# A change to a kernel

A Trainium2 kernel in Tile for eight cores. Each change is traced through the code before it is run; then its result is given, and at the end why.

## The inputs

From the reference program:

~~~python
D_MODEL = 1024
BATCH = 1
SEQ = 512
DEPTH = 1
N_MEM = 256
A_HEADS = 8
A_HEAD_DIM = 64
A_WIDTH = A_HEADS * A_HEAD_DIM
IDX_HEADS = 8
IDX_DIM = 64
TOPK_MAX = 256
Q_BLOCK = 128
CONV_WIDTH = 512
CONV_K = 3
X_HEADS = 4
X_HEAD_DIM = D_MODEL // X_HEADS
D_FF = 2816
ROPE_THETA = 10000.0
EPS = 1e-6
SPLITS = (A_WIDTH, A_HEAD_DIM, A_HEAD_DIM, IDX_HEADS * IDX_DIM, IDX_DIM, IDX_HEADS,
          CONV_WIDTH, CONV_WIDTH, CONV_WIDTH, D_MODEL, D_MODEL)
IN_WIDTH = (A_WIDTH + 2 * A_HEAD_DIM + IDX_HEADS * IDX_DIM + IDX_DIM + IDX_HEADS
            + 3 * CONV_WIDTH + 2 * D_MODEL)
kernel_name = "hybrid_dsa_shortconv_gated_block"
_drawn_inputs = setup_float32
def setup_float32(seed: int = 0) -> dict:
    key = jax.random.key(0)
    ks = iter(jax.random.split(key, 32))
    def w(shape, fan_in):
        return jax.random.normal(next(ks), (DEPTH,) + shape, jnp.float32) * fan_in ** -0.5
    def gain(n):
        return 1.0 + 0.05 * jax.random.normal(next(ks), (DEPTH, n), jnp.float32)
    x = jax.random.normal(next(ks), (BATCH, SEQ, D_MODEL), jnp.float32)
    mem = jax.random.normal(next(ks), (BATCH, N_MEM, D_MODEL), jnp.float32)
    return {
        "x": x,
        "mem": mem,
        "ffn1_pre_g": gain(D_MODEL),
        "ffn1_post_g": gain(D_MODEL),
        "ffn1_w1": w((D_MODEL, D_FF), D_MODEL),
        "ffn1_w3": w((D_MODEL, D_FF), D_MODEL),
        "ffn1_w2": w((D_FF, D_MODEL), D_FF),
        "mix_pre_g": gain(D_MODEL),
        "mix_post_g": gain(D_MODEL),
        "w_in": w((D_MODEL, IN_WIDTH), D_MODEL),
        "conv_w": w((CONV_K, CONV_WIDTH), CONV_K),
        "w_a_out": w((A_WIDTH, D_MODEL), A_WIDTH),
        "w_b_out": w((CONV_WIDTH, D_MODEL), CONV_WIDTH),
        "w_out": w((D_MODEL, D_MODEL), D_MODEL),
        "mem_g": gain(D_MODEL),
        "xattn_pre_g": gain(D_MODEL),
        "xattn_post_g": gain(D_MODEL),
        "xattn_w_q": w((D_MODEL, D_MODEL), D_MODEL),
        "xattn_w_kv": w((D_MODEL, 2 * D_MODEL), D_MODEL),
        "xattn_w_o": w((D_MODEL, D_MODEL), D_MODEL),
        "ffn2_pre_g": gain(D_MODEL),
        "ffn2_post_g": gain(D_MODEL),
        "ffn2_w1": w((D_MODEL, D_FF), D_MODEL),
        "ffn2_w3": w((D_MODEL, D_FF), D_MODEL),
        "ffn2_w2": w((D_FF, D_MODEL), D_FF),
    }
def setup_float32(seed=0):
    import zlib
    import numpy as np
    out = dict(_drawn_inputs(seed))
    spreads = {}
    factors = {'ffn2_pre_g': 3.087, 'ffn2_post_g': 4.123}
    for name, (base, spread) in spreads.items():
        noise = np.random.default_rng([zlib.crc32(name.encode()), seed]).standard_normal(out[name].shape)
        drawn = base * np.exp(spread * noise) if base else spread * noise
        out[name] = __import__('jax').numpy.asarray(drawn.astype(out[name].dtype))
    for name, factor in factors.items():
        out[name] = (out[name] * factor).astype(out[name].dtype)
    return out
def setup_inputs():
    return {k: jnp.asarray(v).astype(jnp.bfloat16) for k, v in setup_float32(0).items()}
~~~

## The kernel

This version passes the check below. Parts that the changes do not touch are left out, as marked.

~~~python
import numpy as np
import ml_dtypes
from concourse import mybir
import concourse.bass as bass
BF = mybir.dt.bfloat16
F32 = mybir.dt.float32
A = mybir.AluOpType
ACTF = mybir.ActivationFunctionType
AX = mybir.AxisListType
P = 128
T = 512
D = 1024
TOK = 64
# ... lines 14 to 20 stand in the diff
        "x": (None, m, None),
        "ffn1_w1": (None, None, m),
        "ffn1_w3": (None, None, m),
        "ffn1_w2": (None, m, None),
# ... lines 25 to 28 left out
def _tables():
    p = np.arange(P)
    ident = np.eye(P, dtype=np.float32)
    dup = (p[:, None] % 64 == p[None, :] % 64).astype(np.float32)
# ... lines 33 to 49 left out
def kernel(tc, ins, outs):
    nc = tc.nc
    V, S, G, PE = nc.vector, nc.scalar, nc.gpsimd, nc.tensor
# ... lines 53 to 56 left out
    groups = [list(range(8))]
    pid = nc.sync.partition_id()
    with tc.sbuf_pool(name="keep", bufs=1) as kp, tc.sbuf_pool(name="work", bufs=2) as wp, tc.psum_pool(name="ps", bufs=7) as pp, tc.psum_pool(name="pw", bufs=1) as pwp, tc.manual_schedule():
        def ps(name):
            t = pp.tile([P, 512], F32, tag="ps", name=name)
            return t
        def load(out, in_):
            nc.sync.dma_start(out=out, in_=in_)
        def pieces(w, src, rows, cols, gates=()):
            n = -(-cols // 712)
            c = -(-cols // n)
            for k in range(rows):
                for row, g in gates:
                    if row == k:
                        S.copy(w[0:1, k, 0:1], g)
                for j in range(0, cols, c):
                    load(w[:, k, j:min(j + c, cols)], src[:, k, j:min(j + c, cols)])
        wps = pwp.tile([P, 512], F32, name="wps")
        def warm(n):
            for _ in range(n):
                PE.matmul(wps[:], lhsT=ident, rhs=cb[:], start=True, stop=True)
        def v3(ap):
            return ap.rearrange("p (k t) -> p k t", t=TOK)
        def fl(t):
            return t[:].rearrange("p k t -> p (k t)")
        def bt(r, n=8):
            return r[:].unsqueeze(1).to_broadcast([P, n, TOK])
        def bg(g, n=8):
            return g.unsqueeze(2).to_broadcast([P, n, TOK])
        def small(nm, n=1, dt=F32):
            return wp.tile([P, n], dt, tag=nm, name=nm)
        B0 = kp.tile([P, 4096], BF, name="B0")
        B1 = kp.tile([P, 4096], BF, name="B1")
        B2 = kp.tile([P, 4096], BF, name="B2")
        def halves(b):
            return [b[:, i * 2048:(i + 1) * 2048].rearrange("p (r f) -> p r f", r=8) for i in range(2)]
        def quarters(b):
            return [b[:, i * 1024:(i + 1) * 1024].rearrange("p (r f) -> p r f", r=8) for i in range(4)]
# ... lines 95 to 100 stand in the diff
        gnames = ["mem_g", "ffn1_post_g", "mix_pre_g", "mix_post_g", "xattn_pre_g", "xattn_post_g", "ffn2_pre_g", "ffn2_post_g"]
        xo = kp.tile([TOK, D], BF, name="xo")
        load(xo[:], ins["x"][0])
        cb = kp.tile([P, 512], BF, name="cb")
        load(cb[:], cb_d[:, :])
        ident, dup, swap, ones = (cb[:, i * P:(i + 1) * P] for i in range(4))
        gv1 = kp.tile([8, P], BF, name="gv1")
        load(gv1[:], ins["ffn1_pre_g"][0, :].rearrange("(o p) -> o p", p=P))
# ... lines 109 to 118 left out
        def ffn_w2(n):
            w2 = kp.tile([P, 3, D], BF, tag="w2", name=n + "w2")
            s2 = ins[n + "_w2"][0]
            pieces(w2, s2[0:256, :].rearrange("(o p) f -> p o f", p=P), 2, D)
            for j in range(2):
                load(w2[0:96, 2, j * 512:(j + 1) * 512], s2[256:352, j * 512:(j + 1) * 512])
            return w2
        f1w13 = ffn_w13("ffn1")
        eps_t = kp.tile([P, 2], F32, name="eps_t")
# ... lines 128 to 137 stand in the diff
                inc = cc.remote_dma_broadcast_einops(dst, src, remote_sem=s, repeat="R p f -> S p R f")
                cc.wait_inc(s, inc, acquire=[dst])
            def alltoall(dst, src):
                s = sems.pop(0)
                inc = cc.remote_dma_broadcast_einops(dst, src, remote_sem=s, rearrange="R p S f -> S p R f")
                cc.wait_inc(s, inc, acquire=[dst])
            g1p = ps("g1p")
# ... lines 145 to 149 left out
            rr = kp.tile([P, TOK], F32, name="rr")
# ... lines 151 to 154 left out
            for i in range(2):
                up = ps("up")
                for k in range(4):
                    PE.matmul(up[:, k * TOK:(k + 1) * TOK], lhsT=xo[:, (i * 4 + k) * P:(i * 4 + k + 1) * P], rhs=ident[0:TOK, 0:TOK], start=True, stop=True)
                ups.append(up)
                if i == 0:
                    PE.matmul(g1p[:, 0:8], lhsT=gv1[:, :], rhs=ident[0:8, 0:8], start=True, stop=True)
                    V.tensor_copy(g1T[:], g1p[:, 0:8])
                sl = slice(4 * i, 4 * i + 4)
                V.tensor_tensor(u1[:, sl, :], v3(up[:, 0:256]), bg(g1T[:, sl], 4), A.mult)
                allgather(u1_r[i], u1[:, sl, :].rearrange("p k t -> p (k t)"))
                S.activation(xsq[:, sl, :], v3(up[:, 0:256]), ACTF.Square)
# ... lines 167 to 175 stand in the diff
            for i in range(2):
                V.tensor_copy(xT[:, 4 * i:4 * i + 4, :], v3(ups[i][:, 0:256]))
            R_all = rr_r[:].rearrange("p r f -> p (r f)")
            warm(4)
            for i, n in enumerate(gnames):
                S.dma_start(out=gv[i * 8:(i + 1) * 8, :], in_=ins[n][0, :].rearrange("(o p) -> o p", p=P))
            S.dma_start(out=gv[64:76, :], in_=ins["conv_w"][0].rearrange("k (c p) -> (k c) p", p=P))
            def wload(name, lo, hi, rows=8, tag=None, gates=()):
                w = kp.tile([P, rows, hi - lo], BF, tag=tag or f"{name}_{lo}", name=f"{name}_{lo}")
                pieces(w, ins[name][0][:, lo:hi].rearrange("(o p) f -> p o f", p=P), rows, hi - lo, gates)
                return w
            memt = [kp.tile([P, D], BF, tag=f"mem{i}", name=f"mem{i}") for i in range(2)]
            for i in range(2):
                for j in range(2):
                    load(memt[i][:, j * 512:(j + 1) * 512], ins["mem"][0, i * P:(i + 1) * P, j * 512:(j + 1) * 512])
            f1w2 = ffn_w2("ffn1")
# ... lines 192 to 200 stand in the diff
            msz = (128, 128, 96)
            CH = ((0, 2), (2, 2), (4, 2), (6, 1), (7, 1))
            def ffn_a(rhs, w13, nm, mid=None):
                w1, w3 = w13
# ... lines 205 to 216 left out
                for k, m, wi in order2:
                    mm(k, m, wi)
                    if (k, wi) == (7, 1):
                        sl = wp.tile([P, T], F32, tag="w2k", bufs=4, name=nm + "silu")
                        h = kp.tile([P, T], BF, tag=f"hid{m}", name=f"{nm}hid{m}")
                        n = msz[m]
                        for q in range(2 if m == 2 else 1):
                            cs = slice(q * 256, q * 256 + 256) if m == 2 else slice(0, 512)
                            V.tensor_tensor(sl[0:n, cs], acc[m, 0][0:n, cs], R_all[0:n, cs], A.mult)
                            S.activation(sl[0:n, cs], sl[0:n, cs], ACTF.Silu)
                        for q in range(2 if m == 2 else 1):
# ... lines 228 to 234 stand in the diff
            def rv1(c):
                d0, n = CH[c]
                return B1[:, d0 * 512:(d0 + n) * 512].rearrange("p (r f) -> p r f", r=8)
            def ffn_b(hid, w2, c):
# ... lines 239 to 241 left out
                else:
                    if c == 3:
                        fs3.append(kp.tile([P, 2, 8, 1, TOK], BF, tag="fs3", name="f1fs3"))
# ... lines 245 to 249 left out
                src = [p_[:].rearrange("p (r t) -> p r t", t=TOK) for p_ in po]
# ... lines 251 to 258 left out
            def post_eps(hss, nm):
                E = kp.tile([P, TOK], F32, tag="E", name=nm)
                V.tensor_scalar(E[:], hss[:], EPS / D, EPS * EPS, A.mult, A.add)
                return E
            class Norm:
                def __init__(self, nm, g1, scale, eps, hb, Sx, g2, E=None):
# ... lines 265 to 269 left out
                    if g2:
                        self.tg = kp.tile([P, 8, TOK], BF, tag="tg_", bufs=1, name=nm + "tg")
                        self.st12 = ps(nm + "st12")
                    self.st0 = ps(nm + "st0")
                def chunk(self, c, F):
                    nm, (d0, n) = self.nm, CH[c]
                    sl = slice(d0, d0 + n)
# ... lines 277 to 280 left out
                    if self.g2:
                        pr = wp.tile([P, 2, 2, TOK], BF, tag="pr", bufs=4, name=nm + "pr")
                        V.tensor_tensor(pr[:, 0:n, 0, :], self.tt[:, sl, :], self.hb[:, sl, :], A.mult)
                        V.tensor_tensor(pr[:, 0:n, 1, :], self.tt[:, sl, :], self.tt[:, sl, :], A.mult)
                        G.tensor_tensor(self.tg[:, sl, :], self.tt[:, sl, :], bg(gcol(self.g2)[:, sl], n), A.mult)
                    self.parts.append((sq, pr))
                def stats(self, c):
                    sq, pr = self.parts[c]
                    n, last = CH[c][1], len(CH) - 1
                    for i in range(n):
                        PE.matmul(self.st0[:, 0:TOK], lhsT=ones, rhs=sq[:, i, :], start=(c == 0 and i == 0), stop=(c == last))
                    if self.g2:
# ... lines 293 to 311 stand in the diff
                        V.tensor_tensor(hg[:, sl], self.tg[:, sl], bt(rb, 4), A.mult)
                        V.tensor_tensor(hg[:, sl], hg[:, sl], xg[:, sl], A.add)
                        if ready:
                            ready(i, hg)
                    a = small("na", TOK)
                    V.tensor_tensor(a[:], self.st12[:, TOK:2 * TOK], r[:], A.mult)
                    V.scalar_tensor_tensor(a[:], self.st12[:, 0:TOK], 2.0, a[:], A.mult, A.add)
                    V.tensor_tensor(a[:], a[:], r[:], A.mult)
                    hss = kp.tile([P, TOK], F32, tag="hss", bufs=2, name=nm + "hss")
                    V.tensor_tensor(hss[:], a[:], self.Sx[:], A.add)
# ... lines 322 to 329 stand in the diff
                    m = kp.tile([P, 8, TOK], F32, tag="fs0", name=nm + "m")
                    G.tensor_tensor(m[:], self.tt[:], bt(r), A.mult)
                    h = kp.tile([P, 8, TOK], F32, tag="h", bufs=2, name=nm + "h")
                    G.tensor_tensor(h[:], m[:], hf[:], A.add)
                    return h
            def next_in(h, gname, nm):
                hb = kp.tile([P, 8, TOK], BF, tag="hb", bufs=2, name=nm + "hb")
                G.tensor_copy(hb[:], h[:])
# ... lines 338 to 348 left out
            mss = kp.tile([P, 4], F32, name="mss")
# ... lines 350 to 356 left out
            wk5t = kp.tile([P, 5, NDT, 128], BF, tag="wk5", name="wk5t")
            wk5 = [wk5t[:, i] for i in range(5)]
# ... lines 359 to 378 left out
            def mem_transpose(k2):
                pt = ps("mpt")
                for k in range(2):
                    for i in range(2):
                        PE.matmul(pt[:, k * 256 + i * P:k * 256 + (i + 1) * P], lhsT=memt[i][:, (k2 * 2 + k) * P:(k2 * 2 + k + 1) * P], rhs=mdg[:, i, :], start=True, stop=True)
                mts.append((k2, pt))
            ffn_b(hid, f1w2, 0)
            mem_stats(0)
# ... lines 387 to 397 stand in the diff
            reds = {}
            def fc(c):
                d0, n = CH[c]
                red = ps("red")
                rv = rv1(c)
                for s in range(8):
                    PE.matmul(red[:, 0:n * TOK], lhsT=ident, rhs=rv[:, s, :], start=(s == 0), stop=(s == 7))
                N1.chunk(c, red[:, 0:n * TOK])
            ffn_b(hid, f1w2, 3)
            ffn_b(hid, f1w2, 4)
            wk_run(2)
# ... lines 409 to 416 stand in the diff
            fc(2)
            N1.stats(1)
            warm(1)
            fc(3)
            N1.stats(2)
            warm(1)
            fc(4)
            N1.stats(3)
            N1.stats(4)
            mem_transpose(0)
            mem_transpose(1)
# ... lines 428 to 434 stand in the diff
                    PE.matmul(pt[0:m, c0:c0 + TOK], lhsT=w[:, k, col:col + m], rhs=x[:, k, :], start=(k == 0), stop=(k == NDT - 1))
            kp5 = ps("kp5")
            for j in range(5):
                proj(kp5, j * TOK, wk5[j], 0, P, hg)
            cr = kp.tile([P, TOK], F32, name="cr")
            sr = kp.tile([P, TOK], F32, name="sr")
            V.tensor_tensor(cr[:], core_t[:, 0:64], r2[:], A.mult)
            V.tensor_tensor(sr[:], core_t[:, 64:128], r2[:], A.mult)
# ... lines 443 to 446 left out
            V.tensor_tensor(ka[:], k5[:, 0:2, :], bt(cr, 2), A.mult)
            V.tensor_tensor(kb[:], k5[:, 2:4, :], bt(sr, 2), A.mult)
            V.tensor_tensor(kvx[:, 0:2, :], ka[:], kb[:], A.add)
            V.tensor_tensor(kvx[:, 2, :], k5[:, 4, :], r2[:], A.mult)
# ... lines 451 to 460 stand in the diff
            for t in range(4):
                proj(qp, t * TOK, w_kq, 128 + t * P, P, hg)
            S.copy(qraw[:, 0:4, :], v3(qp[:, 0:256]))
            mem_evac()
            for k in range(0, 8, 4):
                G.tensor_tensor(mT[:, k:k + 4], mT[:, k:k + 4], gcol("mem_g")[:, k:k + 4].unsqueeze(2).to_broadcast([P, 4, 256]), A.mult)
            wip = ps("wip")
            for k in range(NDT):
                PE.matmul(wip[0:TOK, 0:8], lhsT=hg[:, k, :], rhs=w_kq[:, k, 704:712], start=(k == 0), stop=(k == NDT - 1))
            wcol = kp.tile([P, 4], F32, name="wcol")
            for half in range(2):
                V.tensor_copy(wcol[half * 64:(half + 1) * 64, :].rearrange("p (a b) -> p a b", b=2),
                              wip[0:TOK, 0:8].rearrange("p (b h a) -> p h a b", b=2, h=2)[:, half])
# ... lines 474 to 493 stand in the diff
            for j, (b, t0) in enumerate(JS):
                rp = ps("rp")
                PE.matmul(rp[:], lhsT=qT[b:b + 64, t0:t0 + 2, :], rhs=kvx_r[b:b + 64, :, 64:128], start=True, stop=True)
                rps.append(rp)
            warm(1)
            for j in range(4):
                rl = wp.tile([P, T], BF, tag="rl", bufs=3, name="rl")
                if j % 2 == 0:
                    S.activation(rl[:], rps[j][:], ACTF.Relu)
# ... lines 503 to 508 stand in the diff
                    fill.append(lambda k=k: PE.matmul(pt[:, c0:c0 + TOK], lhsT=w[:, k, col:col + P], rhs=x[:, k, :], start=(k == 0), stop=(k == nk - 1)))
# ... lines 510 to 549 stand in the diff
                G.tensor_tensor(hs[:, :, 0:2], hs[:, :, 0:2], hs[:, :, 2:4], A.add)
                G.tensor_tensor(cext[:, :, 0:2], hs[:, :, 0].rearrange("p (a b) -> p a b", b=2), hs[:, :, 1].rearrange("p (a b) -> p a b", b=2), A.add)
                cwv = gT[:, 64:76]
                z = kp.tile([P, 4, TOK], F32, tag="xq", name="z")
                zt = kp.tile([P, 4, TOK], F32, tag="hid0", name="zt")
                def cw(j):
                    return cwv[:, j * 4:(j + 1) * 4].unsqueeze(2).to_broadcast([P, 4, TOK])
                G.tensor_tensor(z[:], cext[:, :, 0:TOK], cw(0), A.mult)
                G.tensor_tensor(zt[:], cext[:, :, 1:TOK + 1], cw(1), A.mult)
                G.tensor_tensor(z[:], z[:], zt[:], A.add)
# ... lines 560 to 623 stand in the diff
            V.max(m8[:], zz[:])
            oh = small("oh", 8)
            thr = small("thr")
            V.tensor_scalar(oh[:], io8[:], cu[:], None, A.is_equal)
            j8 = small("j8", 8)
            V.tensor_tensor_reduce(j8[:], oh[:], m8[:], 1.0, 0.0, A.mult, A.add, thr[:])
            V.tensor_tensor(thr[:], thr[:], lo[:], A.max)
            mb = kp.tile([P, T], BF, name="mb")
            V.tensor_scalar(mb[:], sh[:], thr[:], -1e30, A.is_lt, A.mult)
# ... lines 633 to 641 left out
            for j, (b, t0) in enumerate(JS):
                lp = ps("lp")
                PE.matmul(lp[:], lhsT=qT[b:b + 64, 4 + t0:6 + t0, :], rhs=kvx_r[b:b + 64, :, 0:64], start=True, stop=True)
                lps.append(lp)
            mkp = ps("mkp")
            for k in range(NDT):
                PE.matmul(mkp[:, 0:256], lhsT=wkv[:, 0, k, :], rhs=mT[:, k, :], start=(k == 0), stop=(k == NDT - 1))
            for mt in range(2):
                for k in range(NDT):
                    PE.matmul(mkp[:, 256 + mt * P:256 + (mt + 1) * P], lhsT=mT[:, k, mt * P:(mt + 1) * P], rhs=wkv[:, 1, k, :], start=(k == 0), stop=(k == NDT - 1))
            ybp = ps("ybp")
            for t in range(8):
# ... lines 654 to 660 stand in the diff
                mx = small(f"mx{j}")
                V.tensor_tensor_reduce(ml[:], lps[j][:], mb[:], -0.125, 3e38, A.add, A.min, mx[:])
                pe = wp.tile([P, T], BF, tag="rl", bufs=3, name="pe")
                sm = small(f"sm{j}")
                S.activation(pe[:], ml[:], ACTF.Exp, bias=mx[:], scale=-1.0, accum_out=sm[:])
                pes.append(pe)
                sms.append(sm)
            def norm_t(j):
                V.reciprocal(sms[j][:], sms[j][:])
# ... lines 670 to 692 left out
            tps.append(norm_t(3))
# ... lines 694 to 696 left out
            pv(2)
            pv(3)
            oT = kp.tile([P, 4, TOK], BF, tag="oT", name="oT")
# ... lines 700 to 710 stand in the diff
                yap = ps("yap")
                for t in range(4):
# ... lines 713 to 719 stand in the diff
                    pt = ps(nm)
                    for i in range(n):
                        for k in range(NDT):
                            PE.matmul(pt[:, i * TOK:(i + 1) * TOK], lhsT=w[:, k, (d0 + i) * P:(d0 + i + 1) * P], rhs=rhs[:, k, :], start=(k == 0), stop=(k == NDT - 1))
                    N.chunk(c, pt[:, 0:n * TOK])
                    if c:
                        N.stats(c - 1)
                N.stats(len(CH) - 1)
                warm(nwarm)
# ... lines 729 to 735 stand in the diff
            xqp = [ps(f"xqp{i}") for i in range(2)]
            for k0 in (0, 4):
                for i in range(2):
                    for t in range(4):
                        for k in range(k0, k0 + 4):
                            PE.matmul(xqp[i][:, t * TOK:(t + 1) * TOK], lhsT=w_xq[:, k, (4 * i + t) * P:(4 * i + t + 1) * P], rhs=ug[:, k, :], start=(t == 0 and k == 0), stop=(t == 3 and k == NDT - 1))
            for i in range(2):
                V.tensor_tensor(xq[:, 4 * i:4 * i + 4], v3(xqp[i][:, 0:256]), bt(r4, 4), A.mult)
            xls = []
            for i in range(2):
                xl = ps("xl")
                for hh in range(2):
                    o, h = 64 * hh, 2 * i + hh
                    for e in range(2):
                        PE.matmul(xl[o:o + 64, 0:256], lhsT=xq[:, 2 * h + e, :], rhs=mkv_r[:, 2 * h + e, 0:256], start=(e == 0), stop=(e == 1))
                xls.append(xl)
# ... lines 752 to 765 stand in the diff
                V.tensor_scalar(xdg[:, i, :], ident, xsm[:, i:i + 1], None, A.mult)
                xtp = ps("xtp")
                for mt in range(2):
                    PE.matmul(xtp[:, mt * P:(mt + 1) * P], lhsT=xpe[:, i, mt * P:(mt + 1) * P], rhs=xdg[:, i, :], start=True, stop=True)
                xtps.append(xtp[:, 0:256].rearrange("p (a b) -> p a b", b=P))
            V.tensor_copy(xpT[:, 0:2, :], xtps[0])
            S.copy(xpT[:, 2:4, :], xtps[1])
            xoa = kp.tile([P, 8, TOK], BF, tag="mA", name="xoa")
            for i in range(2):
                xop2 = ps("xop2")
                for r in range(4):
                    for mt in range(2):
                        PE.matmul(xop2[:, r * TOK:(r + 1) * TOK], lhsT=mkv_r[:, 4 * i + r, 256 + mt * P:256 + (mt + 1) * P], rhs=xpT[:, 2 * i + mt, (r // 2) * 64:(r // 2) * 64 + 64], start=(mt == 0), stop=(mt == 1))
                if i == 0:
                    V.tensor_copy(xoa[:, 0:4], v3(xop2[:, 0:256]))
                else:
                    S.copy(xoa[:, 4:8], v3(xop2[:, 0:256]))
            warm(1)
# ... lines 784 to 790 stand in the diff
            E2 = post_eps(hss3, "E2")
            g4 = gcol("ffn2_post_g")
            fin_r = halves(B0)
            H = 32
# ... lines 795 to 799 left out
            def up_b(a, c, mid=None):
# ... lines 801 to 816 left out
                else:
                    for i in range(2):
# ... lines 819 to 822 left out
                        src = po[:].rearrange("p (e r t) -> p r e t", e=2, t=H)
# ... lines 824 to 830 left out
            def red_b(a, c):
# ... lines 832 to 836 left out
                S.activation(sq[:], F, ACTF.Square)
                V.scalar_tensor_tensor(tt4[:, a, 4 * c:4 * c + 4, :], F, 0.5, g4[:, 4 * c:4 * c + 4].unsqueeze(2).to_broadcast([P, 4, H]), A.mult, A.mult)
                parts[a, c] = sq
            def stat_b(a, c):
                if c == 0:
                    sts[a] = ps(f"n4st{a}")
                for i in range(4):
                    PE.matmul(sts[a][:, 0:H], lhsT=ones, rhs=parts[a, c][:, i, :], start=(c == 0 and i == 0), stop=(c == 1 and i == 3))
# ... lines 845 to 852 stand in the diff
            def fin_b(a):
                fp = ps("fp")
                for g in range(4):
                    for i in range(2):
                        PE.matmul(fp[g * H:(g + 1) * H, i * P:(i + 1) * P], lhsT=h4b[:, a, 2 * g + i, :], rhs=ident, start=True, stop=True, tile_position=(0, g * H))
                fin_s = kp.tile([P, 256], BF, tag=("oT", "yb")[a], name="fin_s")
                V.tensor_copy(fin_s[:], fp[:, 0:256])
                allgather(fin_r[a], fin_s[:])
# ... lines 861 to 877 left out
~~~

## The check

Each version is built for the chip and then run in the instruction-level simulator with its race detector on. The run must end, and the outputs must be finite and agree with the reference within bounds. A version can fail by a data race, a semaphore race, a deadlock, NaN or inf, wrong values, a read of memory that it has not written, or a refusal by the build. The simulator fills memory that was never written with NaN and refuses most reads of bytes that still belong to an earlier tile. Tile gives a tile its slot at its first write; tiles of one tag take their slots in the order in which the code first writes them, while other ready work may be reordered; a deadlock over slots is found when the kernel is built.

## Change 1, to the kernel above

~~~diff
--- before.py
+++ after.py
@@ -14,7 +14,8 @@
 NDT = 8
 FF = 352
 EPS = 1e-6
-NIT = 5
+NIT = 4
+RSQ = ACTF.Abs_reciprocal_sqrt
 def input_shard_spec():
     m = ("core_a", "core_b", "hbm")
     return {
@@ -95,6 +96,8 @@
         u1_r, u2_r = halves(B0), halves(B1)
         rvA, rvB = quarters(B1), quarters(B2)
         mkv_r = B2[:].rearrange("p (r f) -> p r f", r=8)
+        u_r = B0[:].rearrange("p (r f) -> p r f", r=8)
+        g_r = kp.tile([P, 8, 2, TOK], BF, name="g_r")
         kvx_r = kp.tile([P, 8, 192], BF, name="kvx_r")
         rr_r = kp.tile([P, 8, TOK], F32, name="rr_r")
         halo_r = kp.tile([P, 8, 8], BF, name="halo_r")
@@ -128,10 +131,10 @@
         V.memset(eps_t[:, 0:1], EPS)
         V.memset(eps_t[:, 1:2], 4 * EPS)
         dm = kp.tile([P, 2], F32, name="dm")
-        def preload(func, after):
-            S.activation(dm[0:1, 0:1], after, func, scale=0.0)
-        preload(ACTF.Sqrt, eps_t[0:1, 0:1])
-        with tc.collective(replica_groups=groups, shared_outs=[B0[:], B1[:], B2[:], kvx_r[:], halo_r[:], rr_r[:]], sems=21) as cc:
+        def preload(func):
+            S.activation(dm[0:1, 0:1], eps_t[0:1, 0:1], func)
+        preload(RSQ)
+        with tc.collective(replica_groups=groups, shared_outs=[B0[:], B1[:], B2[:], g_r[:], kvx_r[:], halo_r[:], rr_r[:]], sems=23) as cc:
             sems = list(cc.sems)
             def allgather(dst, src):
                 s = sems.pop(0)
@@ -167,9 +170,8 @@
             sxp = ps("sxp")
             for k in range(NDT):
                 PE.matmul(sxp[:, 0:TOK], lhsT=ones, rhs=xsq[:, k, :], start=(k == 0), stop=(k == NDT - 1))
-            S.activation(rr[:], sxp[:, 0:TOK], ACTF.Sqrt, bias=eps_t[:, 0:1], scale=1.0 / D)
-            preload(ACTF.Silu, rr[0:1, 0:1])
-            V.reciprocal(rr[:], rr[:])
+            S.activation(rr[:], sxp[:, 0:TOK], RSQ, bias=eps_t[:, 0:1], scale=1.0 / D)
+            preload(ACTF.Silu)
             allgather(rr_r[:], rr[:])
             Sx = kp.tile([P, TOK], F32, tag="hss", bufs=2, name="Sx")
             V.tensor_copy(Sx[:], sxp[:, 0:TOK])
@@ -192,9 +194,13 @@
             w_kq = wload("w_in", 512, 1224)
             core_t = kp.tile([P, 136], F32, name="core_t")
             load(core_t[:], core_d[bass.ds(pid, 1), :, :].rearrange("o p f -> (o p) f"))
-            w_qa = wload("w_in", 0, 512)
+            w_qc = kp.tile([P, 2, 8, 512], BF, tag="w_16k", name="w_qc")
+            w_qa, w_cb = w_qc[:, 0], w_qc[:, 1]
+            pieces(w_qa, ins["w_in"][0][:, 0:512].rearrange("(o p) f -> p o f", p=P), 8, 512)
             mask_t = kp.tile([P, T], BF, name="mask_t")
             load(mask_t[:], mask_d[bass.ds(pid, 1), :, :].rearrange("o p f -> (o p) f"))
+            mask_b = kp.tile([P, T], BF, name="mask_b")
+            G.tensor_scalar(mask_b[:], mask_t[:], -4.0, None, A.add)
             w_cv = kp.tile([P, 8, 1024], BF, tag="w_in_1736", name="w_in_1736")
             s_cv = ins["w_in"][0][:, 1736:2760].rearrange("(o p) f -> p o f", p=P)
             pieces(w_cv, s_cv, 4, 1024)
@@ -228,7 +234,7 @@
                             cs = slice(q * 256, q * 256 + 256) if m == 2 else slice(0, 512)
                             V.tensor_tensor(h[0:n, cs], sl[0:n, cs], acc[m, 1][0:n, cs], A.mult)
                         hid.append(h)
-                preload(ACTF.Sqrt, sl[0:1, 0:1])
+                preload(RSQ)
                 return hid
             f1fs = {}
             fs3 = []
@@ -293,19 +299,19 @@
                         for i in range(n):
                             PE.matmul(self.st12[:, 0:2 * TOK], lhsT=ones, rhs=pr[:, i, :, :], start=(c == 0 and i == 0), stop=(c == last))
                 def rstd(self):
+                    rb = small("nrb", TOK, BF)
                     r = kp.tile([P, TOK], F32, tag="rstd", bufs=2, name=self.nm + "r")
+                    src, b, sc_ = self.st0[:, 0:TOK], eps_t[:, self.eps:self.eps + 1], 1.0 / D
                     if self.E is not None:
-                        V.scalar_tensor_tensor(r[:], self.st0[:, 0:TOK], 1.0 / D, self.E[:], A.mult, A.add)
-                        S.activation(r[:], r[:], ACTF.Sqrt)
-                    else:
-                        S.activation(r[:], self.st0[:, 0:TOK], ACTF.Sqrt, bias=eps_t[:, self.eps:self.eps + 1], scale=1.0 / D)
-                    V.reciprocal(r[:], r[:])
-                    return r
+                        var = small("nvar", TOK)
+                        V.scalar_tensor_tensor(var[:], src, sc_, self.E[:], A.mult, A.add)
+                        src, b, sc_ = var[:], 0.0, 1.0
+                    S.activation(rb[:], src, RSQ, bias=b, scale=sc_)
+                    S.activation(r[:], src, RSQ, bias=b, scale=sc_)
+                    return rb, r
                 def finish(self, xg, ready=None, mid=None):
                     nm = self.nm
-                    r = self.rstd()
-                    rb = small("nrb", TOK, BF)
-                    V.tensor_copy(rb[:], r[:])
+                    rb, r = self.rstd()
                     hg = kp.tile([P, 8, TOK], BF, tag="hg", bufs=1, name=nm + "hg")
                     for i in range(2):
                         sl = slice(4 * i, 4 * i + 4)
@@ -322,8 +328,7 @@
                     if mid:
                         mid()
                     r2 = kp.tile([P, TOK], F32, tag="rstd2", bufs=2, name=nm + "r2")
-                    S.activation(r2[:], hss[:], ACTF.Sqrt, bias=eps_t[:, 0:1], scale=1.0 / D)
-                    V.reciprocal(r2[:], r2[:])
+                    S.activation(r2[:], hss[:], RSQ, bias=eps_t[:, 0:1], scale=1.0 / D)
                     return hg, r2, r, hss
                 def residual(self, r, hf):
                     nm = self.nm
@@ -387,11 +392,10 @@
             wk_run(4)
             ffn_b(hid, f1w2, 1)
             mem_stats(1)
-            S.activation(mss[:, 2:4], mss[:, 0:2], ACTF.Sqrt, bias=eps_t[:, 0:1], scale=1.0 / D)
+            S.activation(mss[:, 2:4], mss[:, 0:2], RSQ, bias=eps_t[:, 0:1], scale=1.0 / D)
             wk_run(5)
             ffn_b(hid, f1w2, 2)
             wk_run(3)
-            V.reciprocal(mss[:, 2:4], mss[:, 2:4])
             for i in range(2):
                 V.tensor_scalar(mdg[:, i, :], ident, mss[:, 2 + i:3 + i], None, A.mult)
             N1 = Norm("n1", "ffn1_post_g", 0.5, 0, xT, Sx, "mix_pre_g", post_eps(Sx, "E1"))
@@ -409,8 +413,7 @@
             fc(0)
             S.copy(w_cv[0:1, 4, 0:1], f1fs[4][0:1, 4, 0, 0:1])
             pieces(w_cv[:, 4:8], s_cv[:, 4:8], 4, 1024)
-            w_cb = wload("w_in", 1224, 1736)
-            w_g = [wload("w_in", 2760, 3784)]
+            pieces(w_cb, ins["w_in"][0][:, 1224:1736].rearrange("(o p) f -> p o f", p=P), 8, 512)
             fc(1)
             N1.stats(0)
             warm(1)
@@ -428,7 +431,7 @@
             mem_transpose(2)
             warm(2)
             hg, r2, r1, hss1 = N1.finish(xs["xg"], None, mem_evac)
-            preload(ACTF.Exp, r2[0:1, 0:1])
+            preload(ACTF.Exp)
             mem_transpose(3)
             def proj(pt, c0, w, col, m, x):
                 for k in range(NDT):
@@ -451,10 +454,14 @@
             allgather(kvx_r[:], fl(kvx))
             u = kp.tile([P, 8, TOK], BF, tag="u", name="u")
             G.tensor_tensor(u[:], hg[:], bt(r2), A.mult)
+            allgather(u_r, fl(u))
+            w_g = kp.tile([P, 8, 256], BF, name="w_g")
+            for k in range(0, 8, 2):
+                load(w_g[:, k:k + 2], ins["w_in"][0, k * P:(k + 2) * P, bass.ds(pid * 256 + 2760, 256)].rearrange("(o p) f -> p o f", p=P))
+            w_bo = wload("w_b_out", 0, D, rows=4, tag="wk5")
             for i in range(2):
                 for k in range(0, 8, 4):
                     load(wkv[:, i, k:k + 4], ins["xattn_w_kv"][0, k * P:(k + 4) * P, bass.ds(pid * P + i * D, P)].rearrange("(o p) f -> p o f", p=P))
-            w_g.append(wload("w_in", 3784, 4808))
             qraw = kp.tile([P, 8, TOK], BF, tag="hid2", name="qraw")
             qT = kp.tile([P, 8, TOK], BF, name="qT")
             qp = ps("qp")
@@ -474,20 +481,21 @@
             wsel = kp.tile([P, 4, P], BF, name="wsel")
             for j in range(4):
                 V.tensor_scalar(wsel[:, j, :], dup, wcol[:, j:j + 1], None, A.mult)
-            warm(3)
             proj(qp, 4 * TOK, w_qa, 0, P, hg)
             qsp = ps("qsp")
             PE.matmul(qsp[:, 0:256], lhsT=swap, rhs=qraw[:, 0:4, :].rearrange("p k t -> p (k t)"), start=True, stop=True)
             def rope(o):
                 q1 = wp.tile([P, 4, TOK], F32, tag="q1", bufs=1, name="q1")
                 q2 = wp.tile([P, 4, TOK], F32, tag="q2", bufs=1, name="q2")
-                V.tensor_tensor(q1[:], qraw[:, o:o + 4, :], bt(cr, 4), A.mult)
-                V.tensor_tensor(q2[:], v3(qsp[:, o * TOK:(o + 4) * TOK]), bt(sr, 4), A.mult)
-                V.tensor_tensor(qT[:, o:o + 4, :], q1[:], q2[:], A.add)
-            rope(0)
+                return [lambda: V.tensor_tensor(q1[:], qraw[:, o:o + 4, :], bt(cr, 4), A.mult),
+                        lambda: V.tensor_tensor(q2[:], v3(qsp[:, o * TOK:(o + 4) * TOK]), bt(sr, 4), A.mult),
+                        lambda: V.tensor_tensor(qT[:, o:o + 4, :], q1[:], q2[:], A.add)]
+            for f in rope(0):
+                f()
             for t in range(1, 4):
                 proj(qp, (4 + t) * TOK, w_qa, t * P, P, hg)
             S.copy(qraw[:, 4:8, :], v3(qp[:, 256:512]))
+            warm(5)
             JS = ((0, 0), (0, 2), (64, 0), (64, 2))
             sc = ps("sc")
             rps = []
@@ -503,6 +511,8 @@
                 else:
                     V.tensor_scalar(rl[:], rps[j][:], 0.0, None, A.max)
                 PE.matmul(sc[:], lhsT=wsel[:, j, :], rhs=rl[:], start=(j == 0), stop=(j == 3))
+            w_ao = wload("w_a_out", 0, D, rows=4, tag="w_in_512")
+            w_o = wload("w_out", 0, D)
             fill = []
             def q_proj(pt, c0, w, col, x, nk=NDT):
                 for k in range(nk):
@@ -510,40 +520,58 @@
             def run(n):
                 for _ in range(min(n, len(fill))):
                     fill.pop(0)()
+            DL = 0.00196
+            steps, wd = [], 2.02
+            for n in (7, 7, 7):
+                steps.append((n, wd / n))
+                wd = wd / n
+            steps.append((5, (wd + 2 * DL) / 5))
+            offs = [kp.tile([P, 3], F32, name=f"off{it}") for it in range(NIT)]
+            lo = small("lo")
+            V.memset(lo[:], -1.01)
+            for it, (n, d) in enumerate(steps):
+                for half in range(2):
+                    for e in range(n // 2):
+                        v = (half * (n // 2) + e + 1) * d
+                        V.memset(offs[it][half * 64:half * 64 + 64, e:e + 1], v - 1.01 if it == 0 else v + 4.0 - DL if it == NIT - 1 else v)
+            io8 = kp.tile([P, 8], F32, name="io8")
+            for i in range(8):
+                V.memset(io8[:, i:i + 1], 258.0 + 2 * i)
             bmax = small("bmax")
             V.tensor_reduce(bmax[:], sc[:], AX.X, A.max, apply_absolute_value=True)
             V.tensor_scalar(bmax[:], bmax[:], 1e-30, None, A.max)
             V.reciprocal(bmax[:], bmax[:])
+            shb = kp.tile([P, T], BF, tag="mg", name="shb")
+            V.scalar_tensor_tensor(shb[:], sc[:], bmax[:], mask_b[:], A.mult, A.add)
             sh = kp.tile([P, T], F32, tag="mem1", name="sh")
-            V.scalar_tensor_tensor(sh[:], sc[:], bmax[:], mask_t[:], A.mult, A.add)
             PE.matmul(qsp[:, 256:512], lhsT=swap, rhs=qraw[:, 4:8, :].rearrange("p k t -> p (k t)"), start=True, stop=True)
             cvp = ps("cvp")
             for i in range(8):
                 q_proj(cvp, i * TOK, w_cv, i * P, u)
             run(64)
+            cbp = ps("cbp")
+            for i in range(4):
+                q_proj(cbp, i * TOK, w_cb, i * P, u)
+            gp = []
+            for i in range(2):
+                gp.append(ps(f"gp{i}"))
+                for k in range(NDT):
+                    fill.append(lambda i=i, k=k: PE.matmul(gp[i][:], lhsT=w_g[:, k, i * P:(i + 1) * P], rhs=u_r[:, :, k * TOK:(k + 1) * TOK], start=(k == 0), stop=(k == NDT - 1)))
+            np_all = ps("np")
             cv = kp.tile([P, 8, TOK], F32, tag="mem0", name="cv")
             cj = kp.tile([P, T], BF, tag="mA", name="cj")
-            cja = kp.tile([P, T], BF, tag="mg", name="cja")
-            off = kp.tile([P, 2], F32, name="off")
-            for half in range(2):
-                for e in range(2):
-                    V.memset(off[half * 64:half * 64 + 64, e:e + 1], float(half * 2 + e + 1))
-            io8 = kp.tile([P, 8], F32, name="io8")
-            for i in range(8):
-                V.memset(io8[:, i:i + 1], 258.0 + 2 * i)
-            lo0, w = 2.99, 2.02
-            th2 = small("th2", 2)
-            V.tensor_scalar(th2[:], off[:], w / 5, lo0, A.mult, A.add)
-            lo = small("lo")
-            V.memset(lo[:], lo0)
+            cja = kp.tile([P, T], BF, name="cja")
+            rope4 = rope(4)
             st = {}
             def ev0():
                 S.copy(cv[:], v3(cvp[:]))
+                S.activation(sh[:], sc[:], ACTF.Copy, scale=bmax[:])
                 cext = kp.tile([P, 4, TOK + 2], F32, tag="hid1", name="cext")
                 G.tensor_tensor(cext[:, :, 2:], cv[:, 0:4, :], cv[:, 4:8, :], A.mult)
                 halo_s = kp.tile([P, 4, 2], BF, name="halo_s")
                 G.tensor_copy(halo_s[:], cext[:, :, TOK:TOK + 2])
                 allgather(halo_r[:], halo_s[:].rearrange("p a b -> p (a b)"))
+                G.tensor_tensor(sh[:], sh[:], mask_t[:], A.add)
                 hs = wp.tile([P, 8, 8], F32, tag="hsel", bufs=1, name="hsel")
                 G.tensor_tensor(hs[:], halo_r[:].rearrange("p r f -> p f r"), core_t[:, 128:136].unsqueeze(1).to_broadcast([P, 8, 8]), A.mult)
                 G.tensor_tensor(hs[:, :, 0:4], hs[:, :, 0:4], hs[:, :, 4:8], A.add)
@@ -560,64 +588,64 @@
                 G.tensor_tensor(zt[:], cext[:, :, 2:TOK + 2], cw(2), A.mult)
                 G.tensor_tensor(z[:], z[:], zt[:], A.add)
                 st["z"] = z
-                cbp = ps("cbp")
-                for i in range(4):
-                    q_proj(cbp, i * TOK, w_cb, i * P, u)
-                st["cbp"] = cbp
             def ev1():
                 cvb = kp.tile([P, 4, TOK], F32, tag="mkv_s", name="cvb")
-                S.copy(cvb[:], v3(st["cbp"][:, 0:256]))
+                S.copy(cvb[:], v3(cbp[:, 0:256]))
                 yb = kp.tile([P, 4, TOK], BF, tag="yb", name="yb")
                 G.tensor_tensor(yb[:], st["z"][:], cvb[:], A.mult)
                 st["yb"] = yb
-                st["gp"] = []
-                for i in range(2):
-                    gp = ps("gp")
-                    for t in range(8):
-                        q_proj(gp, t * TOK, w_g[i], t * P, u)
-                    st["gp"].append(gp)
-            tg = [kp.tile([P, 8, TOK], BF, name=f"tg{i}") for i in range(2)]
+            g_s = kp.tile([P, 8, 2, TOK], BF, name="g_s")
             def gate(i):
-                S.activation(tg[i][:], v3(st["gp"][i][:]), ACTF.Tanh, scale=0.5)
-            evs = [lambda: (ev0(), rope(4)), ev1, lambda: None, lambda: gate(0), lambda: None]
-            for it in range(NIT):
-                cnt = small("cnt", 2)
-                sp = small("sp", 2, BF)
-                S.activation(cja[:], sh[:], ACTF.Sign, bias=th2[:, 1:2], scale=-1.0, accum_out=cnt[:, 1:2])
-                V.tensor_scalar(cj[:], sh[:], th2[:, 0:1], None, A.is_ge, A.add, accum_out=cnt[:, 0:1])
-                V.tensor_scalar(sp[:, 0:1], cnt[:, 0:1], 127.5, None, A.is_ge)
-                run(32)
-                np_ = ps("np")
-                PE.matmul(np_[:, 0:1], lhsT=dup, rhs=sp[:, 0:1], start=True, stop=False)
-                base = small("base", 2)
+                S.activation(g_s[:, :, i, :], gp[i][:].rearrange("p (r t) -> p r t", t=TOK), ACTF.Tanh, scale=0.5)
+            evs = [ev0, ev1, lambda: None, lambda: gate(0)]
+            fills = [32, 4, 4, 4]
+            th = offs[0]
+            for it, (n, d) in enumerate(steps):
+                src, nv = (shb, 2) if n == 7 else (sh, 1)
+                cnt = small("cnt", 3)
+                sp = small("sp", 3, BF)
+                S.activation(cja[:], src[:], ACTF.Sign, bias=th[:, nv:nv + 1], scale=-1.0, accum_out=cnt[:, nv:nv + 1])
+                for e in range(nv):
+                    V.tensor_scalar(cj[:], src[:], th[:, e:e + 1], None, A.is_ge, A.add, accum_out=cnt[:, e:e + 1])
+                base = small("base", 3)
                 if it < NIT - 1:
-                    V.scalar_tensor_tensor(base[:], off[:], -w * 4 / 25, th2[:], A.mult, A.add)
+                    m = steps[it + 1][0] // 2
+                    V.tensor_scalar(base[:, 0:m], offs[it + 1][:, 0:m], lo[:], None, A.add)
                 else:
-                    V.tensor_scalar(base[:, 0:1], lo[:], w / 5, None, A.add)
-                V.tensor_scalar(sp[:, 1:2], cnt[:, 1:2], 257.0, None, A.is_le)
-                PE.matmul(np_[:, 0:1], lhsT=dup, rhs=sp[:, 1:2], start=False, stop=True)
+                    V.tensor_scalar(base[:, 0:1], lo[:], d, None, A.add)
+                V.tensor_scalar(sp[:, 0:nv], cnt[:, 0:nv], 127.5, None, A.is_ge)
+                run(fills[it])
+                np_ = np_all[:, it:it + 1]
+                for e in range(nv):
+                    PE.matmul(np_, lhsT=dup, rhs=sp[:, e:e + 1], start=(e == 0), stop=False)
+                V.tensor_scalar(sp[:, nv:nv + 1], cnt[:, nv:nv + 1], 257.0, None, A.is_le)
+                PE.matmul(np_, lhsT=dup, rhs=sp[:, nv:nv + 1], start=False, stop=True)
                 if it < NIT - 1:
-                    th2 = small("th2", 2)
-                    V.scalar_tensor_tensor(th2[:], np_[:, 0:1].to_broadcast([P, 2]), w / 5, base[:], A.mult, A.add)
+                    th = small("th", 3)
+                    V.scalar_tensor_tensor(th[:, 0:m], np_.to_broadcast([P, m]), d, base[:, 0:m], A.mult, A.add)
                 else:
                     hi = small("hi")
-                    V.scalar_tensor_tensor(hi[:], np_[:, 0:1], w / 5, base[:, 0:1], A.mult, A.add)
+                    V.scalar_tensor_tensor(hi[:], np_, d, base[:, 0:1], A.mult, A.add)
                 lo_n = small("lo")
-                V.scalar_tensor_tensor(lo_n[:], np_[:, 0:1], w / 5, lo[:], A.mult, A.add)
+                V.scalar_tensor_tensor(lo_n[:], np_, d, lo[:], A.mult, A.add)
                 lo = lo_n
-                w = w / 5
+                if it == NIT - 2:
+                    lo_n = small("lo")
+                    V.tensor_scalar(lo_n[:], lo[:], 4.0 - DL, None, A.add)
+                    lo = lo_n
+                if it < 3:
+                    rope4[it]()
                 evs[it]()
             cu = small("cu")
             S.activation(cja[:], sh[:], ACTF.Sign, bias=hi[:], scale=-1.0, accum_out=cu[:])
             run(1000)
-            w_bo = wload("w_b_out", 0, D, rows=4, tag="wk5")
-            w_ao = wload("w_a_out", 0, D, rows=4, tag="w_in_512")
-            w_o = wload("w_out", 0, D, tag="w_in_1736")
-            w_xq = wload("xattn_w_q", 0, D, tag="w_in_2760")
-            w_xo = wload("xattn_w_o", 0, D, tag="w_in_3784")
+            w_xq = wload("xattn_w_q", 0, D, tag="w_in_1736")
+            w_xo = wload("xattn_w_o", 0, D, tag="w_16k")
             f2w13 = ffn_w13("ffn2")
             f2w2 = ffn_w2("ffn2")
             gate(1)
+            alltoall(g_r[:].rearrange("p r i t -> p r (i t)"), g_s[:].rearrange("p r i t -> p r (i t)"))
+            tg_ = g_r[:].rearrange("p r i t -> p (r i) t")
             zz = wp.tile([P, T], F32, tag="w2k", bufs=4, name="zz")
             V.scalar_tensor_tensor(zz[:], sh[:], hi[:], sh[:], A.is_lt, A.mult)
             m8 = small("m8", 8)
@@ -654,7 +682,7 @@
                 for k in range(4):
                     PE.matmul(ybp[:, t * TOK:(t + 1) * TOK], lhsT=w_bo[:, k, t * P:(t + 1) * P], rhs=st["yb"][:, k, :], start=(k == 0), stop=(k == 3))
             mB = kp.tile([P, 8, TOK], BF, tag="hid1", name="mB")
-            pTp = kp.tile([P, 4, 512], BF, tag="w_in_1224", name="pT")
+            pTp = kp.tile([P, 4, 512], BF, name="pT")
             pes, sms, dgs = [], [], []
             def soft(j):
                 ml = wp.tile([P, T], F32, tag="w2k", bufs=4, name="ml")
@@ -700,11 +728,11 @@
             V.tensor_copy(oT[0:64], v3(op_[0:64, 0:256]))
             S.copy(oT[64:128], v3(op_[64:128, 256:512]))
             warm(2)
-            V.scalar_tensor_tensor(fl(mB), fl(tg[1]), 1.0, ybp[:], A.add, A.mult)
+            V.scalar_tensor_tensor(mB[:], tg_[:, 8:16], 1.0, v3(ybp[:]), A.add, A.mult)
             mkv_s = kp.tile([P, 512], BF, name="mkv_s")
             S.copy(mkv_s[:], mkp[:])
             allgather(mkv_r, mkv_s[:])
-            preload(ACTF.Sqrt, sms[3][0:1, 0:1])
+            preload(RSQ)
             mA = kp.tile([P, 8, TOK], BF, tag="mA", name="mA")
             mg = kp.tile([P, 8, TOK], BF, tag="mg", name="mg")
             for i in range(2):
@@ -713,7 +741,7 @@
                     for k in range(4):
                         PE.matmul(yap[:, t * TOK:(t + 1) * TOK], lhsT=w_ao[:, k, (i * 4 + t) * P:(i * 4 + t + 1) * P], rhs=oT[:, k, :], start=(k == 0), stop=(k == 3))
                 sl = slice(4 * i, 4 * i + 4)
-                V.scalar_tensor_tensor(mA[:, sl, :].rearrange("p k t -> p (k t)"), tg[0][:, sl, :].rearrange("p k t -> p (k t)"), 1.0, yap[:, 0:256], A.add, A.mult)
+                V.scalar_tensor_tensor(mA[:, sl, :], tg_[:, sl, :], 1.0, v3(yap[:, 0:256]), A.add, A.mult)
                 V.tensor_tensor(mg[:, sl, :], mA[:, sl, :], mB[:, sl, :], A.add)
             def dense(w, rhs, nm, N, nwarm=5):
                 for c, (d0, n) in enumerate(CH):
@@ -729,7 +757,7 @@
             N2 = Norm("n2", "mix_post_g", 1.0, 1, hb1, hss1, "xattn_pre_g")
             dense(w_o, mg, "M", N2)
             ug, r4, r3, hss2 = N2.finish(xg2)
-            preload(ACTF.Exp, r4[0:1, 0:1])
+            preload(ACTF.Exp)
             h2 = N2.residual(r3, h1)
             hb2, xg3 = next_in(h2, "ffn2_pre_g", "h2")
             xq = kp.tile([P, 8, TOK], BF, tag="xq", name="xq")
@@ -752,14 +780,14 @@
             warm(6)
             xmx = small("xmx", 2)
             xsm = small("xsm", 2)
-            xpe = kp.tile([P, 2, 256], BF, tag="tg0", name="xpe")
+            xpe = kp.tile([P, 2, 256], BF, name="xpe")
             xdg = kp.tile([P, 2, P], BF, name="xdg")
-            xpT = kp.tile([P, 4, P], BF, tag="tg1", name="xpT")
+            xpT = kp.tile([P, 4, P], BF, name="xpT")
             for i in range(2):
                 V.tensor_reduce(xmx[:, i:i + 1], xls[i][:, 0:256], AX.X, A.max)
                 V.tensor_scalar(xmx[:, i:i + 1], xmx[:, i:i + 1], -0.0625, None, A.mult)
                 S.activation(xpe[:, i, :], xls[i][:, 0:256], ACTF.Exp, bias=xmx[:, i:i + 1], scale=0.0625, accum_out=xsm[:, i:i + 1])
-            preload(ACTF.Sqrt, xsm[0:1, 1:2])
+            preload(RSQ)
             xtps = []
             for i in range(2):
                 V.reciprocal(xsm[:, i:i + 1], xsm[:, i:i + 1])
@@ -784,7 +812,7 @@
             N3 = Norm("n3", "xattn_post_g", 1.0, 0, hb2, hss2, "ffn2_pre_g")
             dense(w_xo, xoa, "C", N3, 12)
             fg, r6, r5, hss3 = N3.finish(xg3, lambda i, t: allgather(u2_r[i], t[:, i * 4:i * 4 + 4, :].rearrange("p k t -> p (k t)")))
-            preload(ACTF.Silu, r6[0:1, 0:1])
+            preload(ACTF.Silu)
             allgather(rr_r[:], r6[:])
             h3 = N3.residual(r5, h2)
             hid = ffn_a(lambda k: u2_r[k // 4][:, :, (k % 4) * TOK:(k % 4 + 1) * TOK], f2w13, "f2")
@@ -845,8 +873,7 @@
             def fin_a(a):
                 r7 = kp.tile([P, H], F32, tag="rstd", bufs=2, name="r7")
                 V.scalar_tensor_tensor(r7[:], sts[a][:, 0:H], 1.0 / D, E2[:, a * H:(a + 1) * H], A.mult, A.add)
-                S.activation(r7[:], r7[:], ACTF.Sqrt)
-                V.reciprocal(r7[:], r7[:])
+                S.activation(r7[:], r7[:], RSQ)
                 h4t = wp.tile([P, 8, H], F32, tag="q1", bufs=1, name="h4t")
                 V.tensor_tensor(h4t[:], tt4[:, a], r7[:].unsqueeze(1).to_broadcast([P, 8, H]), A.mult)
                 V.tensor_tensor(h4b[:, a], h4t[:], h3v[:, a], A.add)
~~~

### Trace

1. The hunks, in order.
- `NIT` goes from 5 to 4; `RSQ = ACTF.Abs_reciprocal_sqrt` is new.
- `u_r` is a view of all of `B0`; `g_r` (2048 B) is new. `preload` loses `after`. `shared_outs` gains `g_r`; `sems` goes from 21 to 23.
- The Sqrt and reciprocal pairs become one `RSQ` activation (`rr`, `mss`, `rstd`, `r2`, `r7`).
- `w_qa` and `w_cb` become halves of `w_qc`, tag `w_16k`. `mask_b` is new.
- `rstd` returns `rb, r`. The two `w_g` loads become one 256-column slice per core.
- `allgather(u_r, ...)` is added; `w_bo`, `w_ao`, `w_o` load earlier, `w_o` under its own tag.
- `rope` returns three lambdas. The search uses 7, 7, 7, 5 segments, the first three on bf16 `shb`. `cbp`, `gp`, `np_all` are allotted before the loop.
- Gates leave through `g_s` and an `alltoall` into `g_r`. `pT`, `cja`, `xpe`, `xpT` leave shared tags; `w_xq`, `w_xo` change tags.

2. Semaphores. Each helper does `sems.pop(0)`. Exactly two calls are added: `allgather(u_r, fl(u))` and `alltoall(g_r...)`. 21 + 2 = 23 matches, and each has its own semaphore.

3. Can a remote write of `u` reach `B0` while a slower core still reads `u1_r` there? A sender needs `hg` and `r2`, so it has finished `N1`, whose `fc(c)` sums `rv[:, s, :]` for all eight sources, chunk 4 included. A source sends its chunks only after `ffn_b(hid, ...)`, and `hid` needs every `ffn_a` matmul that read `u1_r`. The arrival is therefore causally after those reads. `fin_r` later reuses `B0`; its senders have received ffn2 data from every core, which depends on that core's gates and so on its `gp` matmuls. `g_r` has no earlier reader. Closed.

4. Gate indices. Columns start at `pid * 256 + 2760`; for pid 7 that is 4552, ending at 4808 = IN_WIDTH. `gp[i]` is output block i by 512 tokens: the rhs `u_r[:, :, k * TOK:(k + 1) * TOK]` runs over r, then t, and `fl(u)` stored k then t, so K block k matches `w_g[:, k, ...]`. `g_s[:, :, i, :]` takes (r, t). After the exchange `g_r[p, R, i, t]` holds source R's block 2R + i. Thus `tg_[:, 0:8]` is the first gate and `tg_[:, 8:16]` the second, as `mA` and `mB` want. Each of those instructions has one PSUM tensor input. The indices hold.

5. Fill order. `run(64)` drains the 64 `cvp` matmuls. Then 32 for `cbp` and 16 for `gp` are queued. Iteration 0 runs 32, so `cbp` is complete before `ev1`. Iterations 1 and 2 run 4 + 4, completing `gp[0]` before `gate(0)` at iteration 3. Iteration 3 runs 4, and `run(1000)` the last 4 before `gate(1)`. No read precedes its writer.

6. Do the seven `ps` slots deadlock? At iteration 0 the unreleased tiles are `qsp` (to `rope4[1]`), `sc` (to the `sh` activation in `ev0`), `cvp`, `cbp`, `np_all`: five. At iteration 1 `gp[0]` joins, `cvp` and `sc` needing only ACT work that follows `bmax` and PE work already done. `gp[1]` comes at iteration 3, after `cbp` and `qsp` are released. Would a fixed rotation put `cbp` into `qsp`'s slot? In first-write order qp, wip, qsp, four rp, sc, cvp, the next tile would be `qsp`'s successor; in the earlier version that was the first `np`, while `rope(4)` came behind reads of that `np` on VectorE. That version builds, so slots come from whichever are free. Seven suffice.

7. `np_all` columns share one bank. Column `it` is opened by `start=(e == 0)`. The Trainium skill's PSUM page says such a matmul clears written bits over the bank, not data; earlier columns are finished groups, so only data matters. PE's next write depends on `sp`, made on VectorE after its reads of the previous column. No bank conflict there.

8. The search by numbers. For n = 7, `nv` = 2: two VectorE thresholds plus one Sign per half, 6 in all; offsets are (half * 3 + e + 1) * d. Widths: 2.02, 0.2886, 0.0412, 0.00589. For n = 5 there are 4 thresholds and d = (0.00589 + 0.00392) / 5 = 0.00196. At it = 0 `th` is `offs[0]` with -1.01 included. At it = 2, `base` is `offs[3]` + old `lo`, and `offs[3]` carries 4.0 - DL; `lo` is then shifted by the same 4.0 - DL. `hi = np * d + lo + d` at it = 3. These agree.

9. Does bf16 rounding lose the answer? For magnitudes below 1 the half-ulp is at most 2^-9 = 0.00195, below DL = 0.00196, and the last interval is widened by DL on each side. The old start of 2.99 with width 2.02 centres allowed scores on 4, consistent with `mask_b = mask - 4`; the mask table itself is left out. `sh` is rebuilt in fp32 as scale then add. The final window is 0.00196 instead of 0.00065; `m8` covers eight candidates, while 512 scores spread over most of two units put about one in it. Counting agrees: 512 - 2a ≤ 257 is a ≥ 127.5, and `io8` starts at 258 for a = 127.

10. Unwritten columns? `offs[3]` column 2 is never written, but `offs[it + 1][:, 0:m]` has m = 2 there. `cnt`, `sp`, `th` are read only to `nv`. The `lo` tag has two buffers and iteration 2 makes two new tiles; the second needs the slot of the oldest `lo`, last read by the preceding VectorE instruction. No cycle.

11. Tag reuse. `w_bo` over `wk5t` (4096 of 5120 elements): the `kp5` projections precede it. `w_ao` over `w_kq`: last read by `qp` and `wip`, earlier. `w_xq` over `w_cv` and `w_xo` over `w_qc`: both follow `run(1000)`, and both pairs are 16 KiB. `shb` in tag `mg` is last read at iteration 2, and `mg` is written later. `sh` in `mem1` is complete after GpSimd's add, before iteration 3 reads it. That add follows only the issue of the halo gather and waits for no search result.

12. Space. Gone: 32 KiB of old `w_g`, 8 + 8 KiB of `w_cb` and `w_qa`, 2 KiB of `tg`. Added: 16 + 16 KiB (`w_16k`, `w_out`), `w_g` 4, `pT` 4, `g_r` 2, `g_s` 2, and `mask_b`, `cja`, `xpe`, `xpT` 1 each: 48 against 50, with small tiles besides. No visible growth.

13. Operand legality. `G.tensor_scalar` on `mask_b` stays in SBUF. `ACTF.Copy` with `scale=bmax[:]` is a per-partition fp32 pointer, which the skill's ScalarE page lists for ACTIVATE. That page warns about `Rsqrt` and `Reciprocal`; on `Abs_reciprocal_sqrt` the Trainium skill does not say. Its inputs are means of squares plus epsilon, so positive and finite. `rb` and `r` are both written before `finish` uses them. `preload` reads the memset `eps_t` and writes an unread `dm`.

14. Weighing. No step left a fault standing. The riskiest new access is the remote write of `u` into `B0`; the eight-source sum `for s in range(8)` in `fc` closes it. Remaining doubt lies in builder acceptance of the new activation and in the unseen mask table. The forecast is a pass.

Verdict before the run: it passes the check (chance of passing: 81 in 100).

### Result

The version passed the check.

## Why change 1 passed

A near version read memory that it had not written, or went out of bounds:

~~~text
concourse.bass_interp.WorkerFailure: Worker process crashed during simulation: 4 (exit code 1), 5 (exit code 1), 6 (exit code 1)
Worker 4 raised RuntimeError: Attempt to read data for sbuf tensor off3_800 (id: 97) accessed memory that's partially uninitialized
(The other workers' errors are in this exception's `raised`, and on stderr.)
~~~

From that version to this one:

~~~diff
--- before.py
+++ after.py
@@ -610,5 +610,6 @@
                 base = small("base", 3)
                 if it < NIT - 1:
-                    V.tensor_scalar(base[:], offs[it + 1][:], lo[:], None, A.add)
+                    m = steps[it + 1][0] // 2
+                    V.tensor_scalar(base[:, 0:m], offs[it + 1][:, 0:m], lo[:], None, A.add)
                 else:
                     V.tensor_scalar(base[:, 0:1], lo[:], d, None, A.add)
@@ -622,5 +623,5 @@
                 if it < NIT - 1:
                     th = small("th", 3)
-                    V.scalar_tensor_tensor(th[:], np_.to_broadcast([P, 3]), d, base[:], A.mult, A.add)
+                    V.scalar_tensor_tensor(th[:, 0:m], np_.to_broadcast([P, m]), d, base[:, 0:m], A.mult, A.add)
                 else:
                     hi = small("hi")
~~~

The version holds because the thresholds of its last search step are built only from the offset columns that were written. Each tile in `offs` has three columns, and the loop `for e in range(n // 2)` writes them: columns 0 to 2 for the three entries with n = 7, but only 0 and 1 for the last, where n = 5. Column 2 of `offs[3]` is never written.

At it = 2 the line `m = steps[it + 1][0] // 2` gives 5 // 2 = 2. `base` then reads `offs[it + 1][:, 0:m]`, and `th` is built from `base[:, 0:m]`. At it = 3, `nv` is 1, so `th` is read at columns 0 and 1 only.

The near version read `offs[it + 1][:]`, all three columns. Its message names `off3_800` and "partially uninitialized" memory: the tile named `off{it}` with it = 3. The new line that sets `m`, the widths on the `base` line with that read, and the matching widths in `th` are the only differences. The deciding rule, that a read of unwritten bytes is refused, comes from the check and the message; the column counts come from the code.

The other large risk, `u` landing in `B0`, is ordered by data: a sender's `hg` needs partial sums from all eight cores, and each core sends those after its own reads of `u1_r`.

The trace in hindsight. The forecast was right. One detail of step 1 is false: in `rstd` the Sqrt and reciprocal pair becomes two `RSQ` activations, one for `rb` and one for `r`, not one. The verdict does not rest on it. Step 10 decided the matter: it saw that column 2 of `offs[3]` stays unwritten and that m = 2 keeps the read off it, which is exactly where the near version fell. It gave that one sentence, while step 14 ranked the `B0` write as the riskiest access.

Recounted and agreeing: 21 + 2 = 23 semaphores, fills of 32, 4, 4, 4 with 4 left, widths 0.2886, 0.0412, 0.00589 and d = 0.00196, and 48 KiB added against 50 removed.

Step 6 inferred slot choice from the earlier version's build; step 9 leaned on the mask table, which is left out, and step 13 left `Abs_reciprocal_sqrt` open. The pass settles all three for the check only; behaviour on a chip is not run.

To carry over. When a loop's steps change to unequal sizes but share tiles of one width, compare the columns that each step's writer loop fills with the columns that the next step's reads cover, above all at the step where the size shrinks.
